# A change to a kernel

A Trainium2 kernel in Tile for eight cores. Each change is traced through the code before it is run; then its result is given, and at the end why.

## The inputs

From the reference program:

~~~python
D_MODEL = 1024
BATCH = 1
SEQ = 1024
DEPTH = 1
GLA_HEADS = 4
GLA_DK = 64
GLA_DV = 128
GLA_RANK = 16
GLA_TAU = 16.0
GLA_CHUNK = 16
DIFF_HEADS = 4
DIFF_DH = 64
DIFF_DV = 2 * DIFF_DH
Q_BLOCK = 128
ALIBI_MAX_BIAS = 8.0
D_FF = 2816
EPS = 1e-6
N_BRANCH = 2
N_MOD = 9
GLA_KW = GLA_HEADS * GLA_DK
GLA_VW = GLA_HEADS * GLA_DV
DIFF_QW = DIFF_HEADS * 2 * DIFF_DH
DIFF_VW = DIFF_HEADS * DIFF_DV
IN_SIZES = (GLA_KW, GLA_KW, GLA_VW, GLA_VW, GLA_RANK, DIFF_QW, DIFF_QW, DIFF_VW, N_BRANCH * D_MODEL)
IN_COLS = GLA_KW * 2 + GLA_VW * 2 + GLA_RANK + DIFF_QW * 2 + DIFF_VW + N_BRANCH * D_MODEL
kernel_name = "hybrid_gla_diffattn_macaron_adaln"
_drawn_inputs = setup_float32
def setup_float32(seed: int = 0) -> dict:
    key = jax.random.key(0)
    ks = jax.random.split(key, 24)
    L, D = DEPTH, D_MODEL
    nrm = jax.random.normal
    def gain(k, n):
        return 1.0 + 0.02 * nrm(k, (L, n), jnp.float32)
    return {
        "x": nrm(ks[0], (BATCH, SEQ, D), jnp.float32),
        "c": nrm(ks[1], (BATCH, D), jnp.float32),
        "w_ada": nrm(ks[2], (L, D, N_MOD * D), jnp.float32) * (0.5 * D ** -0.5),
        "b_ada": 0.02 * nrm(ks[3], (L, N_MOD * D), jnp.float32),
        "ffn1_norm": gain(ks[4], D),
        "ffn1_w_in": nrm(ks[5], (L, D, 2 * D_FF), jnp.float32) * D ** -0.5,
        "ffn1_w_out": nrm(ks[6], (L, D_FF, D), jnp.float32) * D_FF ** -0.5,
        "mix_norm": gain(ks[7], D),
        "w_in": nrm(ks[8], (L, D, IN_COLS), jnp.float32) * D ** -0.5,
        "gla_alpha_w2": nrm(ks[9], (L, GLA_RANK, GLA_KW), jnp.float32) * GLA_RANK ** -0.5,
        "gla_alpha_b": 0.1 * nrm(ks[10], (L, GLA_KW), jnp.float32),
        "gla_head_norm": gain(ks[11], GLA_DV),
        "diff_lq1": 0.1 * nrm(ks[12], (L, DIFF_DH), jnp.float32),
        "diff_lk1": 0.1 * nrm(ks[13], (L, DIFF_DH), jnp.float32),
        "diff_lq2": 0.1 * nrm(ks[14], (L, DIFF_DH), jnp.float32),
        "diff_lk2": 0.1 * nrm(ks[15], (L, DIFF_DH), jnp.float32),
        "diff_head_norm": gain(ks[16], DIFF_DV),
        "w_branch_a": nrm(ks[17], (L, GLA_VW, D), jnp.float32) * GLA_VW ** -0.5,
        "w_branch_b": nrm(ks[18], (L, DIFF_VW, D), jnp.float32) * DIFF_VW ** -0.5,
        "w_out": nrm(ks[19], (L, D, D), jnp.float32) * D ** -0.5,
        "ffn2_norm": gain(ks[20], D),
        "ffn2_w_in": nrm(ks[21], (L, D, 2 * D_FF), jnp.float32) * D ** -0.5,
        "ffn2_w_out": nrm(ks[22], (L, D_FF, D), jnp.float32) * D_FF ** -0.5,
        "final_norm": 1.0 + 0.02 * nrm(ks[23], (D,), jnp.float32),
    }
def setup_float32(seed=0):
    import zlib
    import numpy as np
    out = dict(_drawn_inputs(seed))
    spreads = {}
    factors = {'b_ada': 2.951,
     'ffn1_norm': 8.0,
     'mix_norm': 8.0,
     'gla_alpha_b': 8.0,
     'gla_head_norm': 23.342,
     'diff_lq1': 7.387,
     'diff_lk1': 3.125,
     'diff_lq2': 64.0,
     'diff_lk2': 6.233,
     'diff_head_norm': 64.0,
     'ffn2_norm': 30.442,
     'final_norm': 8.42}
    for name, (base, spread) in spreads.items():
        noise = np.random.default_rng([zlib.crc32(name.encode()), seed]).standard_normal(out[name].shape)
        drawn = base * np.exp(spread * noise) if base else spread * noise
        out[name] = __import__('jax').numpy.asarray(drawn.astype(out[name].dtype))
    for name, factor in factors.items():
        out[name] = (out[name] * factor).astype(out[name].dtype)
    return out
def setup_inputs():
    return {k: jnp.asarray(v).astype(jnp.bfloat16) for k, v in setup_float32(0).items()}
~~~

## The kernel

This version passes the check below. Parts that the changes do not touch are left out, as marked.

~~~python
import numpy as np
from concourse import mybir, bass
from concourse.libnrt import (
    TRN2_NUM_CORES_PER_NODE as NODE,
    PhysicalAddress,
    get_dma_mask_from_physical,
    logical_to_physical_core_id,
)
from concourse.kernels.custom_comms.operand import DstId, remote_transfer
BF = mybir.dt.bfloat16
HF = mybir.dt.float16
F32 = mybir.dt.float32
# ... lines 13 to 15 left out
G = [list(range(8))]
SYNC = mybir.DependencyInfo(mybir.DependencyClass.Sync, mybir.DependencyReason.DATA)
# ... lines 18 to 25 left out
    t = np.zeros((8, 16), np.float32)
    for r in range(8):
        h, z = r // 2, r % 2
        t[r, 0:8] = [1.0 if m < r else 0.0 for m in range(8)]
        t[r, 8] = float(z == 0)
        t[r, 9] = float(z == 1)
        t[r, 10] = 128.0 * z
        t[r, 11] = 8.0 * 2.0 ** (-8.0 * (h + 1) / 4.0)
    return t
def kernel(tc, ins, outs):
    nc = tc.nc
    V, S, P, T = nc.vector, nc.scalar, nc.gpsimd, nc.tensor
    pid = nc.sync.partition_id()
    z = nc.sync.snap(pid % 2)
    def put(cc, sem, dst_of, out_of, in_of):
        got = []
        for arm in tc.SwitchCoreId([mybir.EngineType.Pool], n=4 * NODE):
            rank = arm.logical % 8
            base = arm.logical - rank
            def mask(a, b):
                pa = logical_to_physical_core_id(base + a, arm.node_id_4, trn_type="TRN2")
                pb = logical_to_physical_core_id(base + b, arm.node_id_4, trn_type="TRN2")
                return pb, get_dma_mask_from_physical(pa, pb)
            d = dst_of(rank)
            if d is not None:
                pd, m = mask(rank, d)
                cc.remote_dma_fused(
                    [
                        remote_transfer(
                            dst_ids=[DstId(rid=arm.pa.rid, pnc=PhysicalAddress.from_phys(pd).pnc)],
                            dma_engine_mask=m,
                            remote_sem=sem.sem,
                            src=in_of(rank),
                            dst=out_of(rank),
                        )
                    ]
# ... lines 62 to 102 stand in the diff
        tc.manual_schedule(),
    ):
        def big():
            return pp.tile([128, 2, 512], F32, name="big", tag="big", bufs=2)
        def sm(shape=(128, 512), dt=F32):
            return pp.tile(list(shape), dt, name="sm", tag="sm", bufs=4)
        def ring(shape):
            return sb.tile(list(shape), BF, name="w", tag="w", bufs=22)
        def s4(shape, dt=F32):
            return sb.tile(list(shape), dt, name="s4", tag="s4", bufs=4)
        def s2(shape, dt=BF):
            return sb.tile(list(shape), dt, name="s2", tag="s2", bufs=5)
        def st(n=8):
            return sb.tile([128, n], F32, name="st", tag="st", bufs=16)
        dmy = sb.tile([128, 8], F32, name="dmy")
        wada = ins["w_ada"]
        crow = sb.tile([8, 128], BF, name="crow")
        rows1 = sb.tile([24, 128], BF, name="rows1")
        rows2 = sb.tile([76, 128], BF, name="rows2")
# ... lines 122 to 124 left out
        S.dma_start(out=crow[:], in_=vec(ins["c"]))
        S.dma_start(out=rows1[0:8, :], in_=vec(ins["ffn1_norm"]))
        S.dma_start(out=rows1[8:24, :], in_=vec(ins["b_ada"], 0, 16))
        x2 = sb.tile([128, 2, 1024], BF, name="x2", tag="X4a")
        nc.sync.dma_start(out=x2[:, 0, :], in_=ins["x"][0, bass.ds(pid * 128, 128), :])
        adaA = sb.tile([128, 8, 256], BF, name="adaA", tag="X4c")
        adaA_dma = nc.sync.dma_start(out=adaA[:], in_=wada[0, :, bass.ds(pid * 256, 256)].rearrange("(k p) f -> p k f", p=128))
        nc.sync.dma_start(out=x2[:, 1, :], in_=ins["x"][0, bass.ds(nc.s_assert_within(pid * 128 + 128 - z * 256, 0, 896), 128), :])
        S.preload_act_table_set("silu_and_others")
        flow = []
        def ld(out, in_):
            n = out.shape[1]
            h = max(1, n // 2)
            for k in range(0, n, h):
# ... lines 139 to 146 stand in the diff
            c0 = max(0, c * 256 - 128)
            if c == 0:
                first = ring((128, 2, 8, 128))
                t = [first[:, 0], first[:, 1]]
            else:
                t = [ring((128, 8, 256))[:] for _ in range(2)]
            for gu in range(2):
                ld(out=t[gu], in_=W[0, :, bass.ds(z * 1408 + (gu * 2816 + c0), wd)].rearrange("(k p) f -> p k f", p=128))
            return t
        def load_rows(W, n):
            ts = []
            for c in range((n + 1) // 2):
# ... lines 159 to 161 left out
                ts.append(t)
            return ts
        def load_cols(W, c0, n):
            ts = []
            for c in range(0, n, 256):
                t = ring((128, 8, 256))
                ld(out=t[:], in_=W[0, :, c0 + c : c0 + c + 256].rearrange("(k p) f -> p k f", p=128))
                ts.append(t)
            return ts
        F1 = ins["ffn1_w_in"]
        f1i = [ffn_in_piece(F1, c) for c in range(2)]
        nc.sync.dma_start(out=rows2[0:8, :], in_=vec(ins["mix_norm"]))
        nc.sync.dma_start(out=rows2[8:16, :], in_=vec(ins["ffn2_norm"]))
        nc.sync.dma_start(out=rows2[16:72, :], in_=vec(ins["b_ada"], 16, 56))
        nc.sync.dma_start(out=rows2[72:74, :], in_=vec(ins["gla_alpha_b"]))
        nc.sync.dma_start(out=rows2[74:75, :], in_=vec(ins["gla_head_norm"]))
        nc.sync.dma_start(out=rows2[75:76, :], in_=vec(ins["diff_head_norm"]))
# ... lines 179 to 182 left out
        w2b = sb.tile([16, 256], BF, name="w2b")
        nc.sync.dma_start(out=w2b[:], in_=ins["gla_alpha_w2"][0, :, :])
        lqk = sb.tile([128, 4, 64], BF, name="lqk")
        for i, n in enumerate(("diff_lq1", "diff_lk1", "diff_lq2", "diff_lk2")):
            nc.sync.dma_start(out=lqk[:, i, :], in_=ins[n][0, :].partition_broadcast(128))
        adaB = []
        for i in range(4):
# ... lines 190 to 192 left out
            adaB.append(t)
        f1i += [ffn_in_piece(F1, c) for c in range(4, 6)]
        f1o = load_rows(ins["ffn1_w_out"], 11)
        ones = sb.tile([128, 128], BF, name="ones")
# ... lines 197 to 201 left out
        ident = sb.tile([128, 128], BF, name="ident")
        P.affine_select(out=ident[:], in_=ones[:], pattern=[[-1, 128]], compare_op=OP.is_equal, fill=0.0, base=0, channel_multiplier=1)
        identh = sb.tile([128, 128], HF, name="identh")
# ... lines 205 to 207 left out
        P.memset(ones16[:], 1)
        P.affine_select(out=cmask[:], in_=ones16[:], pattern=[[1, 128]], compare_op=OP.is_ge, fill=0.0, base=0, channel_multiplier=-1)
        def rstd(out, ssq, n, w):
            t = sb.tile([128, w], F32, name="rst%d" % w, tag="rst%d" % w, bufs=2)
            V.tensor_scalar(out=t[:], in0=ssq, scalar1=1.0 / n, scalar2=EPS, op0=OP.mult, op1=OP.add)
            P.tensor_tensor(out=out, in0=t[:], in1=mh[:, 0:w], op=OP.pow)
# ... lines 214 to 216 left out
        pc = sm((128, 8), BF)
        T.transpose(pc[:, 0:8], crow[:], ident[0:8, 0:8])
        cact = sb.tile([128, 8], HF, name="cact")
        S.activation(out=cact[:], in_=pc[:, 0:8], func=AF.Silu)
        ssx = st(3)
        junk = s2((128, 1024))
        S.activation(out=junk[:], in_=x2[:, 0, :], func=AF.Square, accum_out=ssx[:, 0:1])
        pc1 = sm((128, 24), BF)
        T.transpose(pc1[:, 0:24], rows1[:], ident[0:24, 0:24])
        warm = sm((128, 128))
        def warmup(n):
            for _ in range(n):
                T.matmul(warm[:, 0:128], ones[:], ones[:], start=True, stop=True)
        warmup(24)
        cols1 = sb.tile([128, 24], F32, name="cols1")
        V.tensor_copy(out=cols1[:], in_=pc1[:, 0:24])
        modc = sb.tile([128, 72], F32, name="modc")
        gA = sb.tile([128, 8, 2], F32, name="gA")
        gB = sb.tile([128, 8, 7], F32, name="gB")
        def ada(wt, nt, dst):
            pm = sm((128, 8))
            for t in range(nt):
                for k in range(8):
# ... lines 240 to 248 stand in the diff
                T.matmul(pm[:, t : t + 1], adaA[:, k, t * 128 : t * 128 + 128], cact[:, k : k + 1], start=(k == 0), stop=(k == 7))
        warmup(16)
        mine = sb.tile([128, 2], F32, name="mine2")
        V.tensor_copy(out=mine[:], in_=pm[:, 0:2])
        junk = s2((128, 1024))
        V.scalar_tensor_tensor(out=junk[:, 0:512], in0=x2[:, 1, 0:512], scalar=1.0, in1=x2[:, 1, 0:512], op0=OP.mult, op1=OP.mult, accum_out=ssx[:, 1:2])
        junk = s2((128, 1024))
        S.activation(out=junk[:, 0:512], in_=x2[:, 1, 512:1024], func=AF.Square, accum_out=ssx[:, 2:3])
        V.tensor_tensor(out=ssx[:, 1:2], in0=ssx[:, 1:2], in1=ssx[:, 2:3], op=OP.add)
        rx = st(2)
        t2_ = st(2)
        V.tensor_scalar(out=t2_[:, 0:2], in0=ssx[:, 0:2], scalar1=1.0 / 1024, scalar2=EPS, op0=OP.mult, op1=OP.add)
        with tc.collective(replica_groups=G, shared_outs=[gA[:]], sems=1) as cc:
            inc = cc.remote_dma_broadcast_einops(gA[:], mine[:], remote_sem=cc.sems[0], repeat="R p f -> S p R f")
            P.tensor_tensor(out=rx[:, 0:2], in0=t2_[:, 0:2], in1=mh[:, 0:2], op=OP.pow)
            cc.wait_inc(cc.sems[0], inc, acquire=[gA[:]])
        dgx = sb.tile([128, 2, 128], HF, name="dgx")
# ... lines 266 to 269 left out
        for d in range(8):
            for o in range(2):
                T.matmul(puv[d // 4][:, d % 4, o, :], x2[:, o, d * 128 : d * 128 + 128], dgx[:, o, :], start=True, stop=True)
        A1 = sb.tile([128, 8], F32, name="A1")
        V.tensor_tensor(out=modc[:, 0:16], in0=gA[:].rearrange("p a b -> p (a b)"), in1=cols1[:, 8:24], op=OP.add)
        V.scalar_tensor_tensor(out=A1[:], in0=modc[:, 8:16], scalar=1.0, in1=cols1[:, 0:8], op0=OP.add, op1=OP.mult)
        uT = sb.tile([128, 2, 8, 128], HF, name="uT", tag="uT")
        for d in range(8):
            src = puv[d // 4][:, d % 4, :, :]
            if d % 2 == 0:
# ... lines 280 to 285 stand in the diff
        w2 = sb.tile([16, 256], F32, name="w2")
        T8 = sb.tile([128, 1024], F32, name="T8", tag="X4b")
        P.iota(out=T8[:], pattern=[[1, 1024]], base=-768, channel_multiplier=-1, allow_small_or_imprecise_dtypes=True)
        P.tensor_scalar(out=T8[:], in0=T8[:], scalar1=tab[:, 10:11], scalar2=None, op0=OP.subtract)
        tm = s4((128, 1024))
        P.tensor_scalar(out=tm[:], in0=T8[:], scalar1=0.0, scalar2=-3e30, op0=OP.is_gt, op1=OP.mult)
        P.tensor_scalar(out=T8[:], in0=T8[:], scalar1=tab[:, 11:12], scalar2=None, op0=OP.mult)
        P.tensor_tensor(out=T8[:], in0=T8[:], in1=tm[:], op=OP.add)
        nm = sb.tile([128, 8], F32, name="nm")
        zz = sb.tile([128, 8], F32, name="zz")
# ... lines 296 to 299 left out
        def misc(ft):
            if ft == 2:
                pt = sm((128, 8, 128), BF)
# ... lines 303 to 305 left out
            if ft == 4:
                pc2 = sm((128, 76), BF)
# ... lines 308 to 311 left out
            if ft == 5:
# ... lines 313 to 318 left out
            if ft == 8:
                ada(adaB, 7, gB)
        def ffn_in_ft(uT, wi, dst, ft, toks, dt, scale):
            w = wi[(ft + 1) // 2]
            off = ((ft + 1) % 2) * 128 if ft else 0
            n = toks.stop - toks.start
            ps = sm((128, 2, n * 128))
            for gu in range(2):
                for k in range(8):
                    T.matmul(ps[:, gu, 0 : n * 128].rearrange("p (o t) -> p o t", o=n), w[gu][:, k, off : off + 128], uT[:, toks, k, :], start=(k == 0), stop=(k == 7))
            sg = sb.tile([128, n * 128], dt, name="sg", tag="sg", bufs=3)
            S.activation(out=sg[:], in_=ps[:, 0, 0 : n * 128], func=AF.Silu)
            a, b = sg[:], ps[:, 1, 0 : n * 128]
            if n == 1:
                a, b = [t.rearrange("p (b t) -> p b t", b=2) for t in (a, b)]
            V.scalar_tensor_tensor(out=dst, in0=a, scalar=scale, in1=b, op0=OP.mult, op1=OP.mult)
        for ft in range(11):
            ffn_in_ft(uT, f1i, aT[:, ft, :], ft, slice(0, 2), HF, 0.125)
            misc(ft)
        V.tensor_tensor(out=modc[:, 16:72], in0=gB[:].rearrange("p a b -> p (a b)"), in1=cols2[:, 16:72], op=OP.add)
# ... lines 339 to 345 left out
        V.tensor_scalar(out=gt3[:], in0=modc[:, 64:72], scalar1=0.5, scalar2=None, op0=OP.mult)
        V.scalar_tensor_tensor(out=A2[:], in0=modc[:, 32:40], scalar=1.0, in1=cols2[:, 0:8], op0=OP.add, op1=OP.mult)
        V.scalar_tensor_tensor(out=A3[:], in0=modc[:, 56:64], scalar=1.0, in1=cols2[:, 8:16], op0=OP.add, op1=OP.mult)
        WI = ins["w_in"]
        wdq = load_cols(WI, 1552, 512)
        wdk = load_cols(WI, 2064, 512)
        wdv = load_cols(WI, 2576, 512)
        wgqk = load_cols(WI, 0, 512)
        wga = sb.tile([128, 8, 16], BF, name="wga")
        nc.sync.dma_start(out=wga[:], in_=WI[0, :, 1536:1552].rearrange("(k p) f -> p k f", p=128))
# ... lines 356 to 363 stand in the diff
            for i in range(4):
                for k in range(nk):
                    T.matmul(ps[:, i, :], wt[k // 2][:, k % 2, (4 * c + i) * 128 : (4 * c + i) * 128 + 128], rhs(k), start=(k == 0), stop=(k == nk - 1))
            return ps
        for c in range(2):
            o = out_T(c, f1o, lambda k: aT[:, k, 128:256], 11)
            for i in range(4):
                S.activation(out=sendb[c][:, i, :], in_=o[:, i, :], func=AF.Copy, scale=gt1[:, 4 * c + i : 4 * c + i + 1])
        S.preload_act_table_set("natural_log_exp_and_others")
        S.activation(out=ls[:, 0:2], in_=ls[:, 0:2], func=AF.Exp)
        nlam = sb.tile([128, 1], F32, name="nlam")
        V.tensor_scalar(out=nlam[:], in0=ls[:, 1:2], scalar1=ls[:, 0:1], scalar2=LAM0, op0=OP.subtract, op1=OP.subtract)
        isc = sb.tile([128, 1], F32, name="isc")
        S.activation(out=isc[:], in_=nlam[:], func=AF.Abs)
        V.tensor_scalar(out=isc[:], in0=isc[:], scalar1=1.0, scalar2=None, op0=OP.add)
# ... lines 379 to 385 stand in the diff
            hA = s4((128, 8, 128))
            for i in range(8):
                V.tensor_scalar(out=hA[:, i, :], in0=hT[:, i, :], scalar1=A[:, i : i + 1], scalar2=None, op0=OP.mult)
            tmp = s4((128, 8, 128))
            for i in range(8):
                V.tensor_tensor(out=tmp[:, i, :], in0=hA[:, i, :], in1=r[:], op=OP.mult)
                if i in (4, 6, 7):
                    V.tensor_scalar(out=dst(i), in0=tmp[:, i, :], scalar1=B[:, i : i + 1], scalar2=None, op0=OP.add)
                else:
                    S.activation(out=dst(i), in_=tmp[:, i, :], func=AF.Identity, bias=B[:, i : i + 1])
        for i in range(8):
            if i % 4 == 0:
                po = out_T(i // 4, f1o, lambda k: aT[:, k, 0:128], 11)
            V.scalar_tensor_tensor(out=h1T[:, i, :], in0=po[:, i % 4, :], scalar=gt1[:, i : i + 1], in1=xT[:, i, :], op0=OP.mult, op1=OP.add)
        sq = s2((128, 8, 128))
        pssq = sm((128, 128))
        for g in range(2):
            gs_ = slice(4 * g, 4 * g + 4)
            V.tensor_tensor(out=h1T[:, gs_, :], in0=h1T[:, gs_, :], in1=recvb[g][:], op=OP.add)
            S.activation(out=sq[:, gs_, :], in_=h1T[:, gs_, :], func=AF.Square)
            for i in range(4 * g, 4 * g + 4):
                T.matmul(pssq[:, 0:128], ones[:], sq[:, i, :], start=(i == 0), stop=(i == 7))
# ... lines 408 to 414 stand in the diff
                for k in range(8):
                    T.matmul(ps[:, c, :], w[c // 2][:, k, (c % 2) * 128 : (c % 2) * 128 + 128], u2[:, k, :], start=(k == 0), stop=(k == 7))
            return ps
        def proj(w):
            ps = sm((128, 512))
            for c in range(2):
                for k in range(8):
                    T.matmul(ps[:, c * 256 : c * 256 + 256], u2[:, k, :], w[c][:, k, :], start=(k == 0), stop=(k == 7))
            return ps
        sv = [t[:].rearrange("p (h z) f -> p h z f", z=2) for t in srcA]
        def twice(i, c, ps):
            src = ps[:, 0:2, :].unsqueeze(2).to_broadcast([128, 2, 2, 128])
            if c == 0:
                S.activation(out=sv[i][:, 0:2], in_=src, func=AF.Copy)
            else:
                V.tensor_copy(out=sv[i][:, 2:4], in_=src)
        for i, w in enumerate((wdq, wdk)):
            for c in range(2):
                ps = sm((128, 2, 128))
                for a in range(2):
                    for k in range(8):
                        T.matmul(ps[:, a, :], w[c][:, k, a * 128 : a * 128 + 128], u2[:, k, :], start=(k == 0), stop=(k == 7))
                twice(i, c, ps)
        for c in range(2):
            ps = sm((128, 2, 128))
# ... lines 440 to 449 stand in the diff
            nb = 2 * j + 2
            sps = [big(), big()]
            for c in range(0, nb, 4):
                for i in range(2):
                    n = min(4, nb - c)
                    T.matmul(
                        sps[i][:, c // 4, 0 : n * 128].rearrange("p (b f) -> p b f", f=128),
                        qs[i * 64 : i * 64 + 64, j, :],
                        rcvA[1][i * 64 : i * 64 + 64, c : c + n, :],
                        start=True,
# ... lines 460 to 462 left out
        def soft_dve(j):
# ... lines 464 to 466 left out
            for i in range(2):
# ... lines 468 to 473 left out
                a["sp"].append(sp)
        def soft_act(j):
            a = att[j]
            n = a["nb"] * 128
            for i in range(2):
                p_ = s2((128, 1024))
                S.activation(out=p_[:, 0:n], in_=a["sp"][i][:, 0:n], func=AF.Exp, bias=a["m"][:, i : i + 1], accum_out=a["l"][:, i : i + 1])
                a["p"].append(p_)
        def diag(j):
# ... lines 483 to 486 left out
            dg = sb.tile([128, 2, 128], HF, name="dga", tag="dga", bufs=2)
# ... lines 488 to 490 left out
        def pat(j):
            a = att[j]
            nb = a["nb"]
            at = s2((128, 8, 128))
            for c in range(0, nb, 4):
                n = min(4, nb - c)
                ps = sm((128, 4, 128))
                for b in range(n):
                    for i in range(2):
                        T.matmul(ps[:, b, :], a["p"][i][:, (c + b) * 128 : (c + b) * 128 + 128], a["dg"][:, i, :], start=(i == 0), stop=(i == 1))
                S.activation(out=at[:, c : c + n, :], in_=ps[:, 0:n, :], func=AF.Copy)
            a["at"] = at
        def pv_(j):
            a = att[j]
            pod = sm((128, 128))
            a["o"] = pod[:, 0:128]
# ... lines 507 to 513 stand in the diff
            S.activation(out=junk[:], in_=att[j]["o"], func=AF.Square, scale=isc[:], accum_out=ss[:, 0:1])
            rd = st(1)
            rstd_act(rd[:, 0:1], ss[:, 0:1], 128)
            on = sb.tile([128, 128], HF, name="on", tag="on", bufs=2)
            V.tensor_scalar(out=on[:], in0=att[j]["o"], scalar1=rd[:, 0:1], scalar2=isc[:], op0=OP.mult, op1=OP.mult)
            att[j]["on"] = on
        def toB(j):
            ps = sm((128, 128), HF)
            T.transpose(ps[:, 0:128], att[j]["on"][:], identh[:])
            V.tensor_tensor(
                out=srcB[:, 2 * j : 2 * j + 2, :],
# ... lines 525 to 528 left out
        gtT = sb.tile([128, 16, 128], HF, name="gtT")
# ... lines 530 to 536 left out
        gq = sb.tile([128, 2, 128], HF, name="gq")
        gk = sb.tile([128, 2, 128], HF, name="gk")
        S.activation(out=gk[:], in_=ps[:, 2:4, :], func=AF.Copy)
        S.activation(out=gq[:], in_=ps[:, 0:2, :], func=AF.Copy, scale=0.125)
# ... lines 541 to 545 left out
        qv = rcvA[0][:].rearrange("p (j z) f -> p j z f", z=2)
# ... lines 547 to 551 left out
        la = sb.tile([128, 2, 128], F32, name="la", tag="k1", bufs=4)
        lmin = sb.tile([128, 2, 128], F32, name="lmin", tag="k1", bufs=4)
        lb = sb.tile([128, 2, 128], F32, name="lb")
        lx = sb.tile([128, 2, 128], F32, name="lx", tag="k1", bufs=4)
        for a in range(2):
            V.tensor_scalar(out=lx[:, a, :], in0=pla[:, a, :], scalar1=cols2[:, 72 + a : 73 + a], scalar2=None, op0=OP.add)
        S.activation(out=la[:], in_=lx[:], func=AF.Abs)
        V.tensor_scalar(out=lmin[:], in0=lx[:], scalar1=0.0, scalar2=None, op0=OP.min)
        S.activation(out=la[:], in_=la[:], func=AF.Exp, scale=-1.0)
        S.activation(out=la[:], in_=la[:], func=AF.Ln, bias=1.0)
        ps = proj(wgv)
        gv = sb.tile([128, 4, 128], HF, name="gv")
# ... lines 564 to 571 left out
        S.activation(out=gv[:], in_=ps[:].rearrange("p (h f) -> p h f", h=4), func=AF.Copy)
        ek = sb.tile([128, 2, 128], F32, name="ek", tag="k1", bufs=4)
        for a in range(2):
            S.activation(out=ek[:, a, :], in_=lb[:, a, :], func=AF.Exp, scale=-1.0 / 16, bias=bl16[:, a : a + 1])
        kh = sb.tile([128, 2, 128], HF, name="kh")
# ... lines 577 to 580 left out
        graw = sb.tile([128, 4, 128], HF, name="graw")
        pkt = sm((128, 2, 128), HF)
        for a in range(2):
            T.transpose(pkt[:, a, :], kh[:, a, :], identh[:])
        khT = sb.tile([128, 2, 128], HF, name="khT")
        V.tensor_copy(out=khT[:], in_=pkt[:, 0:2, :])
        S.activation(out=graw[:], in_=pr_[:], func=AF.Copy)
        kt = sb.tile([128, 2, 8, 128], BF, name="kt", tag="X4a")
        dks = []
        for a in range(2):
            dk_ = sb.tile([128, 8, 128], F32, name="dk_", tag="dk", bufs=2)
            P.tensor_tensor(
                out=dk_[:],
                in0=mid[:, a * 8 : a * 8 + 8].unsqueeze(2).to_broadcast([128, 8, 128]),
                in1=lb[:, a, :].unsqueeze(1).to_broadcast([128, 8, 128]),
                op=OP.subtract,
            )
            dks.append(dk_)
        pkv = sm((128, 2, 128))
        for h in range(4):
# ... lines 601 to 612 stand in the diff
        gates(0, "act")
        soft_act(2)
        pat(3)
        dq_ = sb.tile([128, 16, 16], F32, name="dq_", tag="k1", bufs=4)
        V.tensor_tensor(out=dq_[:], in0=lbs, in1=mid[:].unsqueeze(2).to_broadcast([128, 16, 16]), op=OP.subtract)
        S.activation(out=dq_[:], in_=dq_[:], func=AF.Exp, scale=1.0 / 16)
        qt = sb.tile([128, 2, 128], BF, name="qt")
        V.scalar_tensor_tensor(out=qt[:].rearrange("p a t -> p (a t)"), in0=dq_[:].rearrange("p a t -> p (a t)"), scalar=1e30, in1=gq[:].rearrange("p a t -> p (a t)"), op0=OP.min, op1=OP.mult)
        scores(1)
        pv_(3)
# ... lines 623 to 637 left out
        gates(2, "act")
        diag(0)
        headnorm(2)
        pv_(1)
        pat(0)
        toB(3)
        headnorm(1)
        toB(2)
        pv_(0)
        gates(3, "dve")
# ... lines 648 to 656 stand in the diff
        for h in range(4):
            a, hh = h // 2, h % 2
            r0 = hh * 64
            for i in range(8):
                T.matmul(psc[:, hh, a * 128 + i * 16 : a * 128 + i * 16 + 16], kt[r0 : r0 + 64, a, i, :], qt[r0 : r0 + 64, a, i * 16 : i * 16 + 16], start=True, stop=True)
        scm = sb.tile([128, 2, 2, 128], BF, name="scm")
        P.memset(scm[:], 0.0)
        qh = sb.tile([128, 2, 128], BF, name="qh")
        V.tensor_tensor(out=qh[:], in0=eq[:], in1=gq[:], op=OP.mult)
        cum = sb.tile([128, 2, 8], F32, name="cum")
        pre = st(2)
        wst = sb.tile([128, 2, 8], F32, name="wst")
        for a in range(2):
            bl = kvg[:, :, 128 + a]
# ... lines 671 to 677 left out
        S.activation(out=wst[:], in_=wst[:], func=AF.Exp, scale=1.0 / 16)
        for hh in range(2):
            V.copy_predicated(out=scm[:, hh], mask=cmask[:].unsqueeze(1).to_broadcast([128, 2, 128]), data=psc[:, hh, 0:256].rearrange("p (a t) -> p a t", a=2))
        stt = sb.tile([128, 2, 128], F32, name="stt", tag="k1", bufs=4)
        stb = sb.tile([128, 2, 128], BF, name="stb")
        for a in range(2):
            for r in range(7):
                kvr = kvg[:, r, 0:128].bitcast(BF)[:, a * 128 : a * 128 + 128]
# ... lines 686 to 698 left out
        for h in range(4):
            junk = sb.tile([128, 128], BF, name="junk", tag="junk", bufs=2)
            S.activation(out=junk[:], in_=ogv[h], func=AF.Square, accum_out=ssg[:, h : h + 1])
        rg = st(4)
        rstd_act(rg[:, 0:4], ssg[:, 0:4], 128)
        S.preload_act_table_set("silu_and_others")
        ogn = sb.tile([128, 4, 128], HF, name="ogn", tag="ogn")
        for h in range(4):
            V.tensor_scalar(out=ogn[:, h, :], in0=ogv[h], scalar1=rg[:, h : h + 1], scalar2=None, op0=OP.mult)
        gth = sb.tile([128, 4, 128], HF, name="gth", tag="gth")
        S.activation(out=gth[:], in_=graw[:], func=AF.Tanh, scale=0.5)
        S.activation(out=gtT[:, 0:8, :], in_=gtT[:, 0:8, :], func=AF.Tanh, scale=0.5)
        S.activation(out=gtT[:, 8:16, :], in_=gtT[:, 8:16, :], func=AF.Tanh, scale=0.5)
        V.scalar_tensor_tensor(out=gth[:], in0=gth[:], scalar=1.0, in1=graw[:], op0=OP.add, op1=OP.mult)
# ... lines 713 to 719 stand in the diff
        wo = load_rows(ins["w_out"], 8)
        f2i = [ffn_in_piece(ins["ffn2_w_in"], c) for c in range(6)]
        f2o = load_rows(ins["ffn2_w_out"], 11)
        fnb = sb.tile([128, 1024], BF, name="fnb")
        nc.sync.dma_start(out=fnb[:], in_=ins["final_norm"][:].partition_broadcast(128))
        def branch(w, yT, g, out_of):
            p = [sm((128, 4, 128)), sm((128, 4, 128))]
            for c in range(2):
                for d in range(4):
                    dd = 4 * c + d
                    for h in range(4):
                        T.matmul(p[c][:, d, :], w[h // 2][:, h % 2, dd * 128 : dd * 128 + 128], yT[:, h, :], start=(h == 0), stop=(h == 3))
# ... lines 732 to 738 stand in the diff
        mixT = s2((128, 8, 128))
        p = [sm((128, 4, 128)), sm((128, 4, 128))]
        for c in range(2):
            for d in range(4):
                dd = 4 * c + d
                for h in range(4):
                    T.matmul(p[c][:, d, :], wbb[h // 2][:, h % 2, dd * 128 : dd * 128 + 128], ybT[:, h, :], start=(h == 0), stop=(h == 3))
            gs_ = slice(4 * c, 4 * c + 4)
            V.scalar_tensor_tensor(out=t2[:, gs_, :], in0=gtT[:, 8 + 4 * c : 12 + 4 * c, :], scalar=1.0, in1=p[c][:], op0=OP.add, op1=OP.mult)
            V.tensor_tensor(out=mixT[:, gs_, :], in0=t1[:, gs_, :], in1=t2[:, gs_, :], op=OP.add)
        S.preload_act_table_set("natural_log_exp_and_others")
        h2T = sb.tile([128, 8, 128], F32, name="h2T", tag="X4b")
        sq = s2((128, 8, 128))
        pssq = sm((128, 128))
        for i in range(8):
            if i % 4 == 0:
                pw = out_T(i // 4, wo, lambda k: mixT[:, k, :], 8)
            V.scalar_tensor_tensor(out=h2T[:, i, :], in0=pw[:, i % 4, :], scalar=gt2[:, i : i + 1], in1=h1T[:, i, :], op0=OP.mult, op1=OP.add)
# ... lines 757 to 766 stand in the diff
        def misc2(ft):
            if ft == 1:
                V.tensor_copy(out=h2b[:], in_=h2T[:])
                ph = sm((128, 8, 128), BF)
                for d in range(8):
                    T.transpose(ph[:, d, :], h2b[:, d, :], ident[:])
                V.tensor_copy(out=h2t[:], in_=ph[:].rearrange("p a b -> p (a b)"))
            if ft in (3, 4):
                n = ft - 3
                pg = sm((128, 512))
                for d in range(4):
                    dg = sb.tile([128, 128], HF, name="dg", tag="dg", bufs=2)
                    V.tensor_scalar(out=dg[:], in0=identh[:], scalar1=gt3[:, n * 4 + d : n * 4 + d + 1], scalar2=None, op0=OP.mult)
                    T.matmul(pg[:, d * 128 : d * 128 + 128], ones[:], dg[:], start=True, stop=True)
                V.tensor_copy(out=g3b[:, n * 512 : n * 512 + 512], in_=pg[:])
# ... lines 782 to 794 stand in the diff
        for b in range(2):
            nc.sync.dma_start(out=h2m[:, b, :], in_=h2t[b * 64 : b * 64 + 64, :])
        O = outs[0][0].rearrange("(t s q b p) f -> b t q p s f", t=2, s=2, q=2, b=2)
        f3s = [sb.tile([64, 1024], F32, name="f3%d" % b, tag="s4", bufs=4) for b in range(2)]
        def mm2(b, n):
            sl = slice(n * 512, n * 512 + 512)
            po = sm((128, 512))
            for ft in range(11):
                T.matmul(po[:], aT2[:, ft, b, :, :], f2o[ft // 2][:, ft % 2, sl], start=(ft == 0), stop=(ft == 10))
            V.tensor_tensor(out=send2[b][64:128, sl], in0=po[64:128, :], in1=g3b[64:128, sl], op=OP.mult)
            V.tensor_tensor(out=f3s[b][:, sl], in0=po[0:64, :], in1=g3b[0:64, sl], op=OP.mult)
            V.tensor_tensor(out=f3s[b][:, sl], in0=f3s[b][:, sl], in1=h2m[:, b, sl], op=OP.add)
        ss2 = [st(2) for _ in range(2)]
        def half(b, n):
            sl = slice(n * 512, n * 512 + 512)
            V.tensor_tensor(out=f3s[b][:, sl], in0=f3s[b][:, sl], in1=recv2[b][n][:], op=OP.add)
            junk = s2((128, 1024))
            S.activation(out=junk[0:64, 0:512], in_=f3s[b][:, sl], func=AF.Square, accum_out=ss2[b][0:64, n : n + 1])
        def fin(b):
            f3, ss = f3s[b], ss2[b]
            V.tensor_tensor(out=ss[0:64, 0:1], in0=ss[0:64, 0:1], in1=ss[0:64, 1:2], op=OP.add)
            ro = st(1)
# ... lines 817 to 830 stand in the diff
        mm2(1, 0)
        half(0, 0)
        half(0, 1)
        fin(0)
        mm2(1, 1)
        swap2(1)
# ... lines 837 to 839 stand in the diff
~~~

## The check

Each version is built for the chip and then run in the instruction-level simulator with its race detector on. The run must end, and the outputs must be finite and agree with the reference within bounds. A version can fail by a data race, a semaphore race, a deadlock, NaN or inf, wrong values, a read of memory that it has not written, or a refusal by the build. The simulator fills memory that was never written with NaN and refuses most reads of bytes that still belong to an earlier tile. Tile gives a tile its slot at its first write; tiles of one tag take their slots in the order in which the code first writes them, while other ready work may be reordered; a deadlock over slots is found when the kernel is built.

## Change 1, to the kernel above

~~~diff
--- before.py
+++ after.py
@@ -62,41 +62,27 @@
                 )
             got.append((rank, sum(bin(mask(q, rank)[1]).count("1") for q in range(8) if dst_of(q) == rank and q != rank)))
         return max(n for _, n in got)
-    def swap(outs_, srcs):
-        n = len(outs_)
-        with tc.collective(replica_groups=G, shared_outs=[o for o in outs_] + [dmy[:]], sems=n + 1) as cc:
-            passed = cc.remote_sem_update_broadcast(cc.sems[n]).ins
-            got = [put(cc, cc.sems[i], lambda r: r ^ 1, lambda r: outs_[i], lambda r: srcs[i]) for i in range(n)]
-            for i in range(n):
-                cc.wait_inc(cc.sems[i], got[i], acquire=[outs_[i]])
-            cc.wait_inc(cc.sems[n], passed.remote_sem_inc(), acquire=[dmy[:]])
-    def to_root(tiles, slot, src):
-        with tc.collective(replica_groups=G, shared_outs=[t[:] for t in tiles] + [dmy[:]], sems=2) as cc:
-            passed = cc.remote_sem_update_broadcast(cc.sems[1]).ins
-            for arm in tc.SwitchCoreId([mybir.EngineType.Pool], n=4 * NODE):
-                rank = arm.logical % 8
-                base = arm.logical - rank
-                def mask(a, b):
-                    pa = logical_to_physical_core_id(base + a, arm.node_id_4, trn_type="TRN2")
-                    pb = logical_to_physical_core_id(base + b, arm.node_id_4, trn_type="TRN2")
-                    return pb, get_dma_mask_from_physical(pa, pb)
-                if rank:
-                    pd, m = mask(rank, 0)
-                    cc.remote_dma_fused(
-                        [
-                            remote_transfer(
-                                dst_ids=[DstId(rid=arm.pa.rid, pnc=PhysicalAddress.from_phys(pd).pnc)],
-                                dma_engine_mask=m,
-                                remote_sem=cc.sems[0].sem,
-                                src=src,
-                                dst=slot(rank),
-                            )
-                        ]
-                    )
-                else:
-                    n = sum(bin(mask(q, 0)[1]).count("1") for q in range(1, 8))
-                    cc.wait_inc(cc.sems[0], n, acquire=[t[:] for t in tiles])
-            cc.wait_inc(cc.sems[1], passed.remote_sem_inc(), acquire=[dmy[:]])
+    class Link:
+        def __init__(self, bufs):
+            self.bufs = bufs
+            self.ctx = tc.collective(replica_groups=G, shared_outs=[b for g in bufs for b in (g if isinstance(g, list) else [g])] + [dmy[:]], sems=len(bufs) + 1)
+            self.cc = self.ctx.__enter__()
+            self.passed = self.cc.remote_sem_update_broadcast(self.cc.sems[-1]).ins
+        def cast(self, i, src, **how):
+            cc = self.cc
+            inc = cc.remote_dma_broadcast_einops(self.bufs[i], src, remote_sem=cc.sems[i], **how)
+            cc.wait_inc(cc.sems[i], inc, acquire=[self.bufs[i]])
+        def swap(self, i, src):
+            cc = self.cc
+            n = put(cc, cc.sems[i], lambda r: r ^ 1, lambda r: self.bufs[i], lambda r: src)
+            cc.wait_inc(cc.sems[i], n, acquire=[self.bufs[i]])
+        def close(self):
+            self.cc.wait_inc(self.cc.sems[-1], self.passed.remote_sem_inc(), acquire=[dmy[:]])
+            self.ctx.__exit__(None, None, None)
+        def to_root(self, i, slot, src):
+            cc = self.cc
+            n = put(cc, cc.sems[i], lambda r: 0 if r else None, slot, lambda r: src)
+            cc.wait_inc(cc.sems[i], n, acquire=self.bufs[i])
     with (
         tc.sbuf_pool(name="sb", bufs=1) as sb,
         tc.psum_pool(name="ps", bufs=1) as pp,
@@ -139,8 +125,9 @@
                 i = nc.sync.dma_start(out=out[:, k : k + h], in_=in_[:, k : k + h])
                 if len(flow) == 4:
                     tc.add_manual_dep(i.ins, adaA_dma.ins.name, SYNC, reason="dma window")
-                if len(flow) >= 3:
-                    tc.add_manual_dep(i.ins, flow[-3].ins.name, SYNC, reason="dma window")
+                win = 5 if len(flow) < 40 else 3
+                if len(flow) >= win:
+                    tc.add_manual_dep(i.ins, flow[-win].ins.name, SYNC, reason="dma window")
                 flow.append(i)
         def ffn_in_piece(W, c):
             wd = 256 if c else 128
@@ -240,9 +227,7 @@
                     T.matmul(pm[:, t : t + 1], wt[t // 2][:, k, (t % 2) * 128 : (t % 2) * 128 + 128], cact[:, k : k + 1], start=(k == 0), stop=(k == 7))
             mine = sb.tile([128, nt], F32, name="mine%d" % nt)
             V.tensor_copy(out=mine[:], in_=pm[:, 0:nt])
-            with tc.collective(replica_groups=G, shared_outs=[dst[:]], sems=1) as cc:
-                inc = cc.remote_dma_broadcast_einops(dst[:], mine[:], remote_sem=cc.sems[0], repeat="R p f -> S p R f")
-                cc.wait_inc(cc.sems[0], inc, acquire=[dst[:]])
+            link.cast(0, mine[:], repeat="R p f -> S p R f")
         pm = sm((128, 8))
         for t in range(2):
             for k in range(8):
@@ -280,6 +265,12 @@
                 V.tensor_scalar(out=uT[:, :, d, :], in0=src, scalar1=A1[:, d : d + 1], scalar2=modc[:, d : d + 1], op0=OP.mult, op1=OP.add)
             else:
                 S.activation(out=uT[:, :, d, :], in_=src, func=AF.Identity, scale=A1[:, d : d + 1], bias=modc[:, d : d + 1])
+        recvb = [sb.tile([128, 4, 128], HF, name="recvb%d" % i) for i in range(2)]
+        rcvA = [sb.tile([128, 8, 128], HF, name="rcvA%d" % i) for i in range(3)]
+        kvg = sb.tile([128, 8, 130], F32, name="kvg", tag="X4c")
+        rcvB = sb.tile([128, 8, 128], HF, name="rcvB")
+        u3p = sb.tile([128, 1, 8, 128], BF, name="u3p")
+        link = Link([gB[:], recvb[0][:], recvb[1][:], rcvA[0][:], rcvA[1][:], rcvA[2][:], kvg[:], rcvB[:], u3p[:, 0]])
         xT = sb.tile([128, 8, 128], BF, name="xT", tag="Y3")
         aT = sb.tile([128, 11, 256], HF, name="aT", tag="aT6")
         cols2 = sb.tile([128, 76], F32, name="cols2")
@@ -356,8 +347,7 @@
         wgv = load_cols(WI, 512, 512)
         wgr = load_cols(WI, 1024, 512)
         wgt = [load_cols(WI, 3088 + i * 512, 512) for i in range(4)]
-        sendb = [sb.tile([128, 4, 128], HF, name="sendb%d" % i) for i in range(2)]
-        recvb = [sb.tile([128, 4, 128], HF, name="recvb%d" % i) for i in range(2)]
+        sendb = [sb.tile([128, 4, 128], HF, name="sendb%d" % i, tag="sb%d" % i) for i in range(2)]
         h1T = sb.tile([128, 8, 128], F32, name="h1T")
         def out_T(c, wt, rhs, nk):
             ps = sm((128, 4, 128))
@@ -379,7 +369,8 @@
         lw = sb.tile([128, 2], F32, name="lw")
         V.reciprocal(out=lw[:, 0:1], in_=isc[:])
         V.tensor_tensor(out=lw[:, 1:2], in0=lw[:, 0:1], in1=nlam[:], op=OP.mult)
-        swap([t[:] for t in recvb], [t[:] for t in sendb])
+        for g in range(2):
+            link.swap(1 + g, sendb[g][:])
         def normed(hT, pssq, A, B, dst):
             r = sb.tile([128, 128], F32, name="rT", tag="rT", bufs=2)
             rstd_act(r[:], pssq[:, 0:128], 1024)
@@ -408,7 +399,6 @@
         u2 = sb.tile([128, 8, 128], HF, name="u2", tag="Y1")
         normed(h1T, pssq, A2, modc[:, 24:32], lambda i: u2[:, i, :])
         srcA = [sb.tile([128, 8, 128], HF, name="srcA%d" % i, tag="srcA%d" % i) for i in range(3)]
-        rcvA = [sb.tile([128, 8, 128], HF, name="rcvA%d" % i) for i in range(3)]
         def proj_T(w, n=4):
             ps = sm((128, 4, 128))
             for c in range(n):
@@ -440,10 +430,8 @@
             for k in range(8):
                 T.matmul(ps[:].rearrange("p a f -> p (a f)"), u2[:, k, :], wdv[c][:, k, :], start=(k == 0), stop=(k == 7))
             twice(2, c, ps)
-        with tc.collective(replica_groups=G, shared_outs=[t[:] for t in rcvA], sems=3) as cc:
-            incs = [cc.remote_dma_broadcast_einops(rcvA[i][:], srcA[i][:], remote_sem=cc.sems[i], rearrange="R p S f -> S p R f") for i in range(3)]
-            for i in range(3):
-                cc.wait_inc(cc.sems[i], incs[i], acquire=[rcvA[i][:]])
+        for i in range(3):
+            link.cast(3 + i, srcA[i][:], rearrange="R p S f -> S p R f")
         qs = sb.tile([128, 4, 128], HF, name="qs")
         att = {}
         def scores(j):
@@ -507,7 +495,6 @@
             for b in range(a["nb"]):
                 T.matmul(a["o"], a["at"][:, b, :], rcvA[2][:, b, :], start=(b == 0), stop=(b == a["nb"] - 1))
         srcB = sb.tile([128, 8, 128], HF, name="srcB", tag="srcA0")
-        rcvB = sb.tile([128, 8, 128], HF, name="rcvB", tag="srcA1")
         def headnorm(j):
             ss = st(1)
             junk = sb.tile([128, 128], BF, name="junk", tag="junk", bufs=2)
@@ -601,12 +588,9 @@
             a, hh = h // 2, h % 2
             T.matmul(pkv[hh * 64 : hh * 64 + 64, a, :], khT[:, a, hh * 64 : hh * 64 + 64], gv[:, h, :], start=True, stop=True)
         kvs = sb.tile([128, 130], F32, name="kvs")
-        kvg = sb.tile([128, 8, 130], F32, name="kvg", tag="X4c")
         V.tensor_copy(out=kvs[:, 0:128].bitcast(BF).rearrange("p (a f) -> p a f", a=2), in_=pkv[:, 0:2, :])
         V.tensor_copy(out=kvs[:, 128:130], in_=lb[:, :, 127])
-        with tc.collective(replica_groups=G, shared_outs=[kvg[:]], sems=1) as cc:
-            inc = cc.remote_dma_broadcast_einops(kvg[:], kvs[:], remote_sem=cc.sems[0], repeat="R p f -> S p R f")
-            cc.wait_inc(cc.sems[0], inc, acquire=[kvg[:]])
+        link.cast(6, kvs[:], repeat="R p f -> S p R f")
         scores(2)
         diag(3)
         soft_dve(2)
@@ -648,9 +632,7 @@
         headnorm(0)
         toB(1)
         toB(0)
-        with tc.collective(replica_groups=G, shared_outs=[rcvB[:]], sems=1) as cc:
-            inc = cc.remote_dma_broadcast_einops(rcvB[:], srcB[:], remote_sem=cc.sems[0], rearrange="R p S f -> S p R f")
-            cc.wait_inc(cc.sems[0], inc, acquire=[rcvB[:]])
+        link.cast(7, srcB[:], rearrange="R p S f -> S p R f")
         eq = sb.tile([128, 2, 128], F32, name="eq", tag="k1", bufs=4)
         S.activation(out=eq[:], in_=lb[:], func=AF.Exp, scale=1.0 / 16)
         psc = big()
@@ -713,7 +695,7 @@
         pyt = sm((128, 4, 128), HF)
         for h in range(4):
             T.transpose(pyt[:, h, :], ogn[:, h, :], identh[:])
-        yaT = sb.tile([128, 4, 128], BF, name="yaT")
+        yaT = sb.tile([128, 4, 128], BF, name="yaT", tag="sb0")
         V.scalar_tensor_tensor(out=yaT[:], in0=pyt[:], scalar=ggl[:], in1=gth[:], op0=OP.mult, op1=OP.mult)
         wba = load_rows(ins["w_branch_a"], 4)
         wbb = load_rows(ins["w_branch_b"], 4)
@@ -732,7 +714,7 @@
                 V.scalar_tensor_tensor(out=out_of(c), in0=gtT[:, g + 4 * c : g + 4 * c + 4, :], scalar=1.0, in1=p[c][:], op0=OP.add, op1=OP.mult)
         t1 = s4((128, 8, 128))
         branch(wba, yaT, 0, lambda c: t1[:, 4 * c : 4 * c + 4, :])
-        ybT = sb.tile([128, 4, 128], HF, name="ybT")
+        ybT = sb.tile([128, 4, 128], HF, name="ybT", tag="sb1")
         rv = rcvB[:].rearrange("p (h z) f -> p h z f", z=2)
         V.tensor_tensor(out=ybT[:], in0=rv[:, :, 0, :], in1=rv[:, :, 1, :], op=OP.add)
         t2 = s4((128, 8, 128))
@@ -757,10 +739,11 @@
             S.activation(out=sq[:, i, :], in_=h2T[:, i, :], func=AF.Square)
         for i in range(8):
             T.matmul(pssq[:, 0:128], ones[:], sq[:, i, :], start=(i == 0), stop=(i == 7))
-        uT3 = sb.tile([128, 2, 8, 128], BF, name="uT3", tag="uT")
+        uT3 = sb.tile([128, 1, 8, 128], BF, name="uT3", tag="uT")
         normed(h2T, pssq, A3, modc[:, 48:56], lambda i: uT3[:, 0, i, :])
         S.preload_act_table_set("silu_and_others")
-        swap([uT3[:, 1]], [uT3[:, 0]])
+        link.swap(8, uT3[:, 0])
+        link.close()
         h2b = s2((128, 8, 128))
         h2t = sb.tile([128, 1024], BF, name="h2t", tag="Y4")
         g3b = sb.tile([128, 1024], F32, name="g3b", tag="dk", bufs=2)
@@ -782,13 +765,14 @@
         aT2 = sb.tile([128, 11, 2, 2, 64], BF, name="aT2", tag="aT6")
         for o in range(2):
             for ft in range(11):
-                ffn_in_ft(uT3, f2i, aT2[:, ft, :, o, :], ft, slice(o, o + 1), BF, 1.0)
+                ffn_in_ft((uT3, u3p)[o], f2i, aT2[:, ft, :, o, :], ft, slice(0, 1), BF, 1.0)
                 if o == 0:
                     misc2(ft)
         og = [[ring((128, 2, 1024)) for _ in range(2)] for _ in range(2)]
         for b in range(2):
-            for t in og[b]:
-                P.memset(t[:], 0.0)
+            P.memset(og[b][0][:, 1:2, :], 0.0)
+            P.memset(og[b][0][64:128, 0:1, :], 0.0)
+            P.memset(og[b][1][:], 0.0)
         send2 = [sb.tile([128, 1024], BF, name="send2%d" % b, tag="Y1" if b else "Y3") for b in range(2)]
         recv2 = [[sb.tile([64, 512], BF, name="recv2%d%d" % (b, n), tag=("srcA1", "srcA2", "gth", "ogn")[2 * b + n]) for n in range(2)] for b in range(2)]
         h2m = sb.tile([64, 2, 1024], BF, name="h2m", tag="X4c")
@@ -817,14 +801,18 @@
             t = st(1)
             V.tensor_scalar(out=t[0:64, 0:1], in0=ss[0:64, 0:1], scalar1=1.0 / 1024, scalar2=EPS, op0=OP.mult, op1=OP.add)
             P.tensor_tensor(out=ro[0:64, 0:1], in0=t[0:64, 0:1], in1=mh[0:64, 0:1], op=OP.pow)
-            yo = og[b][0][0:64, 0, :]
+            yo = s2((128, 1024))[0:64, :]
             V.scalar_tensor_tensor(out=yo, in0=f3[:], scalar=ro[0:64, 0:1], in1=fnb[0:64, :], op0=OP.mult, op1=OP.mult)
-            to_root(og[b], lambda r: og[b][r // 4][(r % 2) * 64 : (r % 2) * 64 + 64, (r // 2) % 2, :], yo)
+            tail.to_root(4 + b, lambda r: og[b][r // 4][(r % 2) * 64 : (r % 2) * 64 + 64, (r // 2) % 2, :], yo)
+            nc.sync.dma_start(out=O[b, 0, 0][:, 0], in_=yo)
             for t in range(2):
                 for q in range(2):
-                    nc.sync.dma_start(out=O[b, t, q], in_=og[b][t][q * 64 : q * 64 + 64, :, :])
+                    s0 = 0 if t or q else 1
+                    nc.sync.dma_start(out=O[b, t, q][:, s0:2], in_=og[b][t][q * 64 : q * 64 + 64, s0:2, :])
         def swap2(b):
-            swap([t[:] for t in recv2[b]], [send2[b][64:128, n * 512 : n * 512 + 512] for n in range(2)])
+            for n in range(2):
+                tail.swap(2 * b + n, send2[b][64:128, n * 512 : n * 512 + 512])
+        tail = Link([recv2[b][n][:] for b in range(2) for n in range(2)] + [[t[:] for t in og[b]] for b in range(2)])
         mm2(0, 0)
         mm2(0, 1)
         swap2(0)
@@ -837,3 +825,4 @@
         half(1, 0)
         half(1, 1)
         fin(1)
+        tail.close()
~~~

### Trace

1. The hunks, in the diff's order.
 - `swap` and `to_root` give way to a class `Link`: one collective held open, one semaphore per buffer plus `cc.sems[-1]` for `passed`, with methods `cast`, `swap`, `to_root`, `close`.
 - `ld`: the load window becomes 5 for the first 40 loads, then 3.
 - `ada`: its own collective becomes `link.cast(0, ...)`.
 - `recvb`, `rcvA`, `kvg` (tag X4c), `rcvB` (no longer tag srcA1) and new `u3p` are made before `link = Link([...])`, which has 9 buffers and 10 semaphores.
 - `sendb` gets tags sb0/sb1, shared later with `yaT` and `ybT`.
 - The swap, the three casts, the kvg cast, the rcvB cast and the u3 swap become link calls 1 to 8, then `link.close()`.
 - `uT3` shrinks to one block; `ffn_in_ft` takes `(uT3, u3p)[o]`.
 - The `og` memsets skip `og[b][0][0:64, 0, :]`; `yo` becomes an s2 tile; the output DMA is split.
 - `tail = Link(...)` has 4 `recv2` buffers and 2 `og` lists, 7 semaphores; `tail.close()` ends the kernel.

2. Link indices. The list is gB(0), recvb0(1), recvb1(2), rcvA0..2(3..5), kvg(6), rcvB(7), u3p(8). The calls are `cast(0`, `swap(1 + g` for 1 and 2, `cast(3 + i` for 3, 4, 5, `cast(6`, `cast(7` and `swap(8`. Each index is used once and has its own semaphore; `sems[-1]` is index 9, met only in `close`. Does a wait share its semaphore with another transfer? No: `remote_sem=cc.sems[i]` and `cc.wait_inc(cc.sems[i], ...)` carry one i, used once.

3. `ada`. Its parameter `dst` is now unused, and the target is `self.bufs[0]`, which is `gB[:]`. The only printed call is `ada(adaB, 7, gB)` at `ft == 8`, and `link` is bound before the `for ft in range(11)` loop. The reader `V.tensor_tensor(out=modc[:, 16:72], in0=gB...)` comes after it. Closed.

4. Buffers opened early. `kvg` has tag X4c, whose earlier tile is `adaA`. The last printed reads of `adaA` are the matmuls `T.matmul(pm[:, t : t + 1], adaA[:, k, ...` into `pm`, before `uT`. The next X4c tile is `h2m`, first written by a DMA that follows `link.close()`. So the order is adaA, kvg, h2m, and opening the link waits only on work already written above it. `recvb`, `rcvA`, `rcvB` and `u3p` have slots of their own. Closed for slots.

5. Space. Per partition, `rcvB` as its own tile adds 8*128*2 = 2048 bytes and `u3p` adds 2048. The sharing of sb0/sb1 removes `yaT` and `ybT`, 1024 each. Tag uT keeps its 4096 from `uT`. Net growth is 2 KiB and the total cannot be formed from the printed lines.

6. Tags sb0 and sb1. Does `yaT` overwrite `sendb[0]` while it is still being sent? `yaT` is a later tile of the tag, so its write waits for the accessors of `sendb[0]`, one of which is the send in `link.swap(1, ...)`. That send waits on nothing later than itself. Closed.

7. `u3p` and `uT3`. `normed` writes `uT3[:, 0, i, :]` for i = 0..7; `link.swap(8, uT3[:, 0])` fills the partner's `u3p[:, 0]`, [128, 8, 128] in BF on both sides. With `slice(0, 1)` the moving operand is `uT[:, 0:1, k, :]`, the former n = 1 shape. For o = 1 the bytes come from `u3p`, acquired in `swap`. Closed.

8. The load window. At len(flow) = 5 the load waits for `flow[-5]` = flow[0]; at 39, for flow[34]; at 40, for flow[37]. Every edge points backwards, so no cycle arises.

9. `og` coverage. Rank r writes `og[b][r // 4][(r % 2) * 64 ..., (r // 2) % 2, :]`. r = 1 gives og[0][64:128, 0]; r = 2 gives og[0][0:64, 1]; r = 7 gives og[1][64:128, 1]. The skipped region is r = 0's. Is it read? For t = q = 0, `s0 = 1`, so the DMA reads `og[b][0][0:64, 1:2, :]`; the block s = 0 comes from `yo`. The other reads are covered by the memsets. Closed.

10. `yo` is `s2((128, 1024))[0:64, :]`, written in full by `V.scalar_tensor_tensor` before it is sent and stored. Five s2 slots serve the `junk` tiles and `yo`. Each `junk` of `half` ends with its activation, and `yo` ends with its send and its output DMA. Nothing here waits forwards.

11. The tail list is recv2[0][0], recv2[0][1], recv2[1][0], recv2[1][1], og[0], og[1]. `tail.swap(2 * b + n` uses 0..3; `tail.to_root(4 + b` uses 4 and 5. The predecessors of tags srcA1, srcA2, gth and ogn are all read before this point. Semaphores match their buffers.

12. `swap` through `put`. `dst_of` is `r ^ 1`. For rank 0 the entry in `got` counts bits of mask(1, 0); for rank 7, of mask(6, 7). Every rank has exactly one sender, so every rank receives something. `put` returns `max(n for _, n in got)`, one Python number for all cores. That is sound only if the ranks' counts agree, which the earlier `swap` relied on in the same way.

13. `to_root` through `put`. `dst_of` is `lambda r: 0 if r else None`. Trips of the arm loop:
 - rank 0: d = None, no transfer. Its entry sums the mask bits over q = 1..7, since `dst_of(q) == 0` for each. Call it N; each sender must increment at least once, so N is at least 7.
 - rank 1: d = 0, one transfer into rank 0. Its entry sums over q with `dst_of(q) == 1`; no q qualifies, so it is 0.
 - rank 4 and rank 7: the same, a transfer to rank 0 and an entry of 0.
 So `put` returns max(N, 0, ...) = N.

14. Who waits for N? The next line is `cc.wait_inc(cc.sems[i], n, acquire=self.bufs[i])`. It stands after `put` has returned, outside its `for arm in tc.SwitchCoreId(...)`, so it belongs to every core's program. The removed version put its wait inside the switch under `else:` of `if rank:`, so only rank 0 waited for the transfers.

15. Could something else raise `sems[4]` on core 1? The increments come from `remote_sem=sem.sem` of each transfer, and its `dst_ids` name `pd`, the physical core of rank 0. `tail.swap` uses sems 0..3, and `passed` uses `sems[-1]`, index 6. On cores 1 to 7 `sems[4]` gets nothing, so it stays at 0 while N is awaited. The Trainium skill's page on debugging hangs names an unsatisfiable semaphore wait as a usual cause of a hang at kernel level.

16. What stands behind that wait? On cores 1 to 7 the output DMAs from `og[0]` need the acquired buffer, and the second `to_root` and `tail.close()` follow in the code. No schedule supplies the missing increments, because no `to_root` transfer targets those cores. The fault holds on every run; index 5 repeats it for b = 1.

17. Weighing. The earlier link calls, the tags, the skipped `og` block and the new window all close; the only open item is the space total, which grows by 2 KiB. The fault met first is the wait on `cc.sems[4]` in `to_root`, which seven of the eight cores make and no core satisfies. The forecast is a run that never ends: a deadlock.

Verdict before the run: it deadlocks (chance of passing: 4 in 100).

### Result

The version deadlocked.

~~~text
concourse.bass_interp.DeadlockException: Deadlock detected!
 Core 6 deadlocked waiting for Sem97 (barrier_Pool_Activation_PE_DVE_SP_release), sem=0 is_ge 1 in instruction I-14541
 Core 6 deadlocked waiting for Sem106 (collective_5_88), sem=16 is_ge 96 in instruction I-26361
~~~

## Trying a fix

Steps 13 to 15 found it: core 6 awaits 96 on Sem106, a sum only `to_root` announces; one swap sender cannot give that. The 16 is likely an earlier use's count. The repair announces each receiving arm's own sum inside its arm, as the removed code did.

~~~diff
--- before.py
+++ after.py
@@ -38,5 +38,5 @@
     pid = nc.sync.partition_id()
     z = nc.sync.snap(pid % 2)
-    def put(cc, sem, dst_of, out_of, in_of):
+    def put(cc, sem, dst_of, out_of, in_of, acquire=None):
         got = []
         for arm in tc.SwitchCoreId([mybir.EngineType.Pool], n=4 * NODE):
@@ -62,4 +62,6 @@
                 )
             got.append((rank, sum(bin(mask(q, rank)[1]).count("1") for q in range(8) if dst_of(q) == rank and q != rank)))
+            if acquire is not None and got[-1][1]:
+                cc.wait_inc(sem, got[-1][1], acquire=acquire)
         return max(n for _, n in got)
     class Link:
@@ -82,6 +84,5 @@
         def to_root(self, i, slot, src):
             cc = self.cc
-            n = put(cc, cc.sems[i], lambda r: 0 if r else None, slot, lambda r: src)
-            cc.wait_inc(cc.sems[i], n, acquire=self.bufs[i])
+            put(cc, cc.sems[i], lambda r: 0 if r else None, slot, lambda r: src, acquire=self.bufs[i])
     with (
         tc.sbuf_pool(name="sb", bufs=1) as sb,
~~~

Only rank 0's arm now announces the sum of its seven senders; the join pads the other arms up to it, so their output DMAs from `og` and the end of the kernel have a count that is met. The swaps pass no `acquire` and stay as they were. The risk is a second fault hidden by the deadlock, such as a race on buffers or semaphores of the long-open collectives. The slot and space plans already passed the build. Chance of passing: 83 in 100.

The patched version passed the check.

The pass confirms that the per-arm count closes the deadlock, and it showed no second fault; the patched version was not run on a chip. The patch cures the fault and gives up nothing of the change. If the 16 is an earlier count, as the try guesses, "a sum only `to_root` announces" is 80, not 96. `Link.swap` still declares one maximum after the join, which holds only while the ranks' counts agree.

## Why change 1 failed

A count declared as in this kernel holds no engine by itself, but later uses of the acquired buffers wait for it, and so does the end of the kernel. A count declared inside an arm is that arm's own, and the join pads the other arms up to the largest. One declared after the join gets no such padding, so each core needs its own senders.

In the starting kernel the `wait_inc` in the `else:` branch gave the protection.

A chip would likely hang too: the program was built, and the Trainium skill's page on debugging hangs lists unsatisfiable semaphore waits as a cause. Not run.

The trace in hindsight. The forecast of a deadlock was right. Steps 13 to 16 decided it.

Step 15 is false in "it stays at 0" if the reported semaphore is this slot, as is likely: the message shows 16, of origin not printed; the shortfall remains. Step 17 is false in "which seven of the eight cores make": all eight declare the count, and seven lack senders. Step 2 is false in "met only in `close`": `Link.__init__` already signals on `self.cc.sems[-1]`, and `close` declares its count; this does not touch the fault.

Step 12's agreement of the ranks' counts rested on unprinted masks; the passing `swap`, in the starting kernel and in the patched version, bears it out. The patched version's pass, with the same buffers, settles step 5's space doubt.

To carry over. When a helper with a per-rank wait is generalised to return one maximum for all cores, check for each rank that some sender really supplies the count it declares, above all where only one rank receives.
